# A change to a kernel

A Trainium2 kernel in Tile for eight cores. Each change is traced through the code before it is run; then its result is given, and at the end why.

## The inputs

From the reference program:

~~~python
D_MODEL = 1024
BATCH = 1
SEQ = 2048
DEPTH = 1
MLA_HEADS = 4
MLA_NOPE = 128
MLA_ROPE = 64
MLA_V = 128
Q_LORA = D_MODEL // 4
KV_LORA = D_MODEL // 8
MLA_QK = MLA_NOPE + MLA_ROPE
MLA_WIDTH = MLA_HEADS * MLA_V
DIFF_HEADS = 4
DIFF_D = 64
DIFF_V = 2 * DIFF_D
DIFF_QK_WIDTH = DIFF_HEADS * 2 * DIFF_D
DIFF_WIDTH = DIFF_HEADS * DIFF_V
MIX_WIDTH = MLA_WIDTH + DIFF_WIDTH
IN_WIDTH = Q_LORA + KV_LORA + MLA_ROPE + 2 * DIFF_QK_WIDTH + DIFF_WIDTH
SPLITS = (Q_LORA, Q_LORA + KV_LORA, Q_LORA + KV_LORA + MLA_ROPE,
          Q_LORA + KV_LORA + MLA_ROPE + DIFF_QK_WIDTH,
          Q_LORA + KV_LORA + MLA_ROPE + 2 * DIFF_QK_WIDTH)
D_FF = 4 * D_MODEL
N_BUCKETS = 32
MAX_DISTANCE = 128
ROPE_THETA = 10000.0
EPS = 1e-6
Q_BLOCK = 128
kernel_name = "hybrid_mla_diffattn_encoder_layer"
_drawn_inputs = setup_float32
def setup_float32(seed: int = 0) -> dict:
    key = jax.random.key(0)
    ks = jax.random.split(key, 24)
    f32 = jnp.float32
    def w(k, shape, fan_in):
        return jax.random.normal(k, shape, f32) * fan_in ** -0.5
    def gain(k, shape):
        return 1.0 + 0.02 * jax.random.normal(k, shape, f32)
    L = DEPTH
    return {
        "x": jax.random.normal(ks[0], (BATCH, SEQ, D_MODEL), f32),
        "attn_norm_w": gain(ks[1], (L, D_MODEL)),
        "w_in": w(ks[2], (L, D_MODEL, IN_WIDTH), D_MODEL),
        "q_a_norm_w": gain(ks[3], (L, Q_LORA)),
        "w_uq": w(ks[4], (L, Q_LORA, MLA_HEADS * MLA_QK), Q_LORA),
        "kv_a_norm_w": gain(ks[5], (L, KV_LORA)),
        "w_ukv": w(ks[6], (L, KV_LORA, MLA_HEADS * (MLA_NOPE + MLA_V)), KV_LORA),
        "mla_q_norm_w": gain(ks[7], (L, MLA_QK)),
        "mla_k_norm_w": gain(ks[8], (L, MLA_QK)),
        "diff_q_norm_w": gain(ks[9], (L, DIFF_D)),
        "diff_k_norm_w": gain(ks[10], (L, DIFF_D)),
        "lambda_q1": 0.1 * jax.random.normal(ks[11], (L, DIFF_D), f32),
        "lambda_k1": 0.1 * jax.random.normal(ks[12], (L, DIFF_D), f32),
        "lambda_q2": 0.1 * jax.random.normal(ks[13], (L, DIFF_D), f32),
        "lambda_k2": 0.1 * jax.random.normal(ks[14], (L, DIFF_D), f32),
        "diff_out_norm_w": gain(ks[15], (L, DIFF_V)),
        "w_out": w(ks[16], (L, MIX_WIDTH, D_MODEL), MIX_WIDTH),
        "mlp_norm_w": gain(ks[17], (L, D_MODEL)),
        "w_up": w(ks[18], (L, D_MODEL, D_FF), D_MODEL),
        "w_down": w(ks[19], (L, D_FF, D_MODEL), D_FF),
        "rel_bias": 0.5 * jax.random.normal(ks[20], (N_BUCKETS, DIFF_HEADS), f32),
    }
def setup_float32(seed=0):
    import zlib
    import numpy as np
    out = dict(_drawn_inputs(seed))
    spreads = {}
    factors = {'q_a_norm_w': 8.0,
     'kv_a_norm_w': 8.0,
     'mla_q_norm_w': 8.0,
     'mla_k_norm_w': 8.0,
     'diff_q_norm_w': 4.787,
     'diff_k_norm_w': 4.698,
     'lambda_k2': 2.838,
     'diff_out_norm_w': 27.606,
     'mlp_norm_w': 9.249}
    for name, (base, spread) in spreads.items():
        noise = np.random.default_rng([zlib.crc32(name.encode()), seed]).standard_normal(out[name].shape)
        drawn = base * np.exp(spread * noise) if base else spread * noise
        out[name] = __import__('jax').numpy.asarray(drawn.astype(out[name].dtype))
    for name, factor in factors.items():
        out[name] = (out[name] * factor).astype(out[name].dtype)
    return out
def setup_inputs():
    return {k: jnp.asarray(v).astype(jnp.bfloat16) for k, v in setup_float32(0).items()}
~~~

## The kernel

This version passes the check below. Parts that the changes do not touch are left out, as marked.

~~~python
import itertools
import math
import ml_dtypes
import numpy as np
import concourse.bass as bass
from concourse import mybir
from concourse.libnrt import PhysicalAddress
from concourse.replica_groups import get_dma_mask_from_physical, logical_to_physical_core_id
BF = mybir.dt.bfloat16
HF = mybir.dt.float16
F32 = mybir.dt.float32
AF = mybir.ActivationFunctionType
ALU = mybir.AluOpType
AX = mybir.AxisListType
EPS = 1e-6
ALL = [list(range(8))]
LAM_INIT = 0.2
WA = 640
WB = 896
NWARM = 8
NCOVER = 6
PRE = 99
ET = mybir.EngineType
DK, DV, DQ = 0, 256, 512
KN, KR, VV, QN, QR = 0, 256, 384, 640, 768
def input_shard_spec():
    return {"rel_bias": (None, ("core_a", "core_b"))}
def _bucket(rel):
    ret = np.where(rel > 0, 16, 0)
    n = np.abs(rel)
    large = 8 + (
        np.log(np.maximum(n, 1).astype(np.float32) / np.float32(8))
        / np.float32(math.log(16.0))
        * np.float32(8)
    ).astype(np.int32)
    large = np.minimum(large, 15)
    return ret + np.where(n < 8, n, large)
def _tables():
# ... lines 39 to 43 left out
    for r in range(8):
# ... lines 45 to 53 left out
        for t in range(8):
            for blk in range(2):
                for c in range(4):
                    kt = blk * 4 + c
                    v = 0.0
                    if h == 0 and kt < t - 1:
                        v = 1.0
                    if h == 1 and kt > t + 1:
                        v = -1.0
                    mask[r, t, kt * 128:(kt + 1) * 128] = v
# ... lines 64 to 78 left out
def kernel(tc, ins, outs):
# ... lines 80 to 91 left out
    def bc(ap, shape, axis):
        return ap.unsqueeze(axis).to_broadcast(shape)
    rcm = tc.sbuf_pool(name="rcv", bufs=1, side="right")
    rcv = rcm.__enter__()
    with tc.sbuf_pool(name="pers", bufs=1) as pers, tc.tile_pool(
        name="dr", bufs=1, space=bass.MemoryType.DRAM
    ) as dr:
        ident = pers.tile([128, 128], BF, name="ident")
        identh = pers.tile([128, 128], HF, name="identh")
        eps = pers.tile([128, 1], F32, name="eps")
        nln64 = pers.tile([128, 1], F32, name="nln64")
        gT = pers.tile([128, 32], F32, name="gT")
        wq = pers.tile([128, 4], F32, name="wq")
        near = rcv.tile([128, 384], HF, name="near")
        corner = pers.tile([128, 2, 128], HF, name="corner")
        nlam = pers.tile([128, 1], F32, name="nlam")
        recvA = rcv.tile([128, 8, WA], HF, name="recvA")
        recvB = rcv.tile([128, 8, WB], HF, name="recvB")
        KD = [rcv.tile([128, 2, 2, 8, 64], HF, name=f"KD{m}") for m in range(2)]
        QD = [rcv.tile([128, 2, 8, 64], HF, name=f"QD{m}") for m in range(2)]
        QM = rcv.tile([128, 2, 8, 64], HF, name="QM")
        QRZ = [rcv.tile([128, 2, 8, 64], HF, name=f"QRZ{o}") for o in range(2)]
        send2 = [rcv.tile([64, 8, 260], HF, name=f"send2_{b}") for b in range(2)]
        for b in range(2):
            nc.gpsimd.memset(send2[b][:, :, 256:260], 0.0)
        ssq = [rcv.tile([128, 8], F32, name=f"ssq_{b}") for b in range(2)]
# ... lines 118 to 121 left out
        with tc.psum_pool(name="ps1", bufs=1) as ps1:
            xt = [p1.tile([128, 1024], BF, name=f"xt{t}") for t in range(2)]
            win = p1.tile([128, 8, 1984], BF, name="win")
            w_in = ins["w_in"][0].rearrange("(k p) f -> p k f", p=128)
            rowsA = p1.tile([8, 128], BF, name="rowsA")
            rows = p1.tile([32, 128], BF, name="rows")
# ... lines 128 to 140 left out
            wukv = p1.tile([128, 1024], BF, name="wukv")
            nc.sync.dma_start(out=wukv[:], in_=ins["w_ukv"][0])
            wuq = p1.tile([128, 2, 768], BF, name="wuq")
            nc.sync.dma_start(out=wuq[:], in_=ins["w_uq"][0].rearrange("(k p) f -> p k f", p=128))
            cs = p1.tile([128, 2, 2, 32], F32, name="cs")
            kmask = p1.tile([128, 1024], BF, name="kmask")
            sel = p1.tile([128, 2], F32, name="sel")
            oh = p1.tile([32, 512], BF, name="oh")
            tab = p1.tile([32, 1], BF, name="tab")
            lr = p1.tile([128, 2], BF, name="lr")
            lv = p1.tile([128, 4, 64], BF, name="lv")
# ... lines 152 to 184 left out
            sendA = p1.tile([128, 8, WA], HF, name="sendA")
            sendB = p1.tile([128, 8, WB], HF, name="sendB")
            sA = sendA[:].rearrange("p (g h) f -> p g h f", h=2)
            sB = sendB[:].rearrange("p (g h) f -> p g h f", h=2)
            def gtile(name="gp"):
                return ps1.tile([128, 512], F32, name=name, tag="g", bufs=5)
            def ttile(name="tp"):
                return ps1.tile([128, 1024], HF, name=name, tag="t", bufs=3)
            def gains(lo, hi):
                tp = ps1.tile([128, 1024], BF, name="gtp", tag="t", bufs=3)
                if lo == 0:
                    nc.tensor.transpose(tp[:, 0:8], rowsA[:], ident[0:8, 0:8])
                else:
                    nc.tensor.transpose(tp[:, 0:32], rows[:], ident[0:32, 0:32])
                nc.vector.tensor_copy(out=gT[:, lo:hi], in_=tp[:, lo:hi])
# ... lines 200 to 202 left out
            warm = ps1.tile([128, 512], F32, name="warm", tag="g", bufs=5)
# ... lines 204 to 206 left out
            junk = p1.tile([128, 1024], BF, name="junk")
            xT = p1.tile([128, 8, 256], HF, name="xT")
            rts = [p1.tile([128, 2], F32, name=f"r{t}") for t in range(2)]
            xns = [p1.tile([128, 1024], HF, name=f"xn{t}") for t in range(2)]
# ... lines 211 to 228 left out
            def proj(t, lo, w):
                ps = gtile()
                for k in range(8):
                    nc.tensor.matmul(
                        ps[:, :w], xT[:, k, t * 128:(t + 1) * 128], win[:, k, lo:lo + w], start=(k == 0), stop=(k == 7)
                    )
                return ps
            def dnorm_gen(t, lo):
                ps = proj(t, lo, 512)
                yield
                sq = pw.tile([128, 512], F32, name="sq")
                nc.scalar.activation(out=sq[:], in_=ps[:], func=AF.Square)
                yield
                ss = pw.tile([128, 8], F32, name="ss")
# ... lines 243 to 247 left out
                nrm = pw.tile([128, 512], HF, name="nrm")
# ... lines 249 to 259 left out
                if lo == 960:
                    dst = sA[:, :, 0, DK + t * 128:DK + t * 128 + 128]
                    nc.vector.tensor_copy(out=dst, in_=tp[:, 0:512].rearrange("p (g f) -> p g f", g=4))
                    nc.gpsimd.tensor_copy(out=sA[:, :, 1, DK + (1 - t) * 128:DK + (1 - t) * 128 + 128], in_=dst)
                else:
                    nc.scalar.activation(
                        out=sA[:, :, t, DQ:DQ + 128], in_=tp[:, 0:512].rearrange("p (g f) -> p g f", g=4), func=AF.Copy, scale=wq[:, 2:3]
                    )
            def dv_gen(t):
                ps = proj(t, 1472, 512)
                yield
                dst = sA[:, :, 0, DV + t * 128:DV + t * 128 + 128]
                nc.scalar.activation(out=dst, in_=ps[:].rearrange("p (g f) -> p g f", g=4), func=AF.Copy)
                yield
                nc.vector.tensor_copy(out=sA[:, :, 1, DV + (1 - t) * 128:DV + (1 - t) * 128 + 128], in_=dst)
            def late_gains():
                gains(8, 32)
                nc.vector.tensor_tensor(out=wq[:, 0:1], in0=gT[:, 19:20], in1=gT[:, 20:21], op=ALU.mult)
                nc.vector.tensor_tensor(out=wq[:, 1:2], in0=gT[:, 21:22], in1=gT[:, 22:23], op=ALU.mult)
                nc.vector.tensor_tensor(out=wq[:, 2:3], in0=gT[:, 23:24], in1=gT[:, 24:25], op=ALU.mult)
                nc.vector.tensor_scalar(out=wq[:, 3:4], in0=gT[:, 25:26], scalar1=1.0 - LAM_INIT, scalar2=None, op0=ALU.mult)
                yield
            ckT = p1.tile([128, 2, 384], HF, name="ckT")
            kr32 = [p1.tile([128, 64], F32, name=f"kr32_{t}") for t in range(2)]
            krr = [p1.tile([128, 64], F32, name=f"krr_{t}") for t in range(2)]
            sk = [p1.tile([128, 3], F32, name=f"sk_{t}") for t in range(2)]
            def rope(dst, src, t, n):
                c = cs[:, t, 0, :].unsqueeze(1).unsqueeze(1).to_broadcast([128, n, 2, 32])
                s_ = cs[:, t, 1, :].unsqueeze(1).unsqueeze(1).to_broadcast([128, n, 2, 32])
                a = pw.tile([128, 4, 2, 32], F32, name="ropea")
                b = pw.tile([128, 4, 2, 32], F32, name="ropeb")
                nc.gpsimd.tensor_tensor(out=a[:, :n], in0=src, in1=c, op=ALU.mult)
                nc.gpsimd.tensor_tensor(out=b[:, :n], in0=src, in1=s_, op=ALU.mult)
                nc.gpsimd.tensor_tensor(out=dst[:, :, 0, :], in0=a[:, :n, 0, :], in1=b[:, :n, 1, :], op=ALU.subtract)
                nc.gpsimd.tensor_tensor(out=dst[:, :, 1, :], in0=a[:, :n, 1, :], in1=b[:, :n, 0, :], op=ALU.add)
            def run(gens, width=3, lag=2):
                for _ in stages(gens, width, lag):
                    pass
            def stages(gens, width=3, lag=2):
                todo, act, n = list(gens), [], 0
                while todo or act:
                    if todo and len(act) < width and n % lag == 0:
                        act.append(todo.pop(0))
                    for ge in list(act):
                        if next(ge, "end") == "end":
                            act.remove(ge)
                    n += 1
                    yield n
            def c_gen(t):
# ... lines 309 to 315 left out
                f = pw.tile([128, 2], F32, name="fck")
# ... lines 317 to 321 left out
                ckn = pw.tile([128, 384], HF, name="ckn")
# ... lines 323 to 335 left out
            def bias_gen():
                lrf = p1.tile([128, 4], F32, name="lrf")
# ... lines 338 to 342 left out
                tb = p1.tile([32, 128], BF, name="tb")
# ... lines 344 to 347 left out
                vrep = p1.tile([128, 512], HF, name="vrep")
                nc.vector.tensor_scalar(out=vrep[:], in0=ps[:], scalar1=lrf[:, 3:4], scalar2=8.0, op0=ALU.subtract, op1=ALU.mult)
                scr = dr.tile([128 * 512], HF, name="scr")
# ... lines 351 to 354 left out
                lp = p1.tile([128, 2, 64], F32, name="lp")
                nc.vector.tensor_tensor(out=lp[:], in0=lv[:, 0:4:2, :], in1=lv[:, 1:4:2, :], op=ALU.mult)
                l2 = p1.tile([128, 2], F32, name="l2")
# ... lines 358 to 367 left out
        acm = tc.sbuf_pool(name="att", bufs=2, side="right")
        ap_ = acm.__enter__()
        with tc.psum_pool(name="psA", bufs=1, reuse_waits="tile") as psa:
            wp = mp = mb = None
            wmp, mmp = tc.sbuf_pool(name="wts", bufs=1, reuse_waits="tile"), tc.sbuf_pool(name="mlp", bufs=1, reuse_waits="tile")
            def open_weights():
# ... lines 374 to 378 left out
                for b in range(2):
                    mixT.append(mp.tile([128, 2, 8, 64], HF, name=f"mixT{b}"))
                    xres.append(mp.tile([128, 1024], BF, name=f"xres{b}"))
                    recv2.append(mp.tile([64, 8, 260], HF, name=f"recv2_{b}"))
# ... lines 383 to 387 left out
                wo = wp.tile([128, 8, 1024], BF, name="wo")
                wup = wp.tile([128, 8, 4096], BF, name="wup")
# ... lines 390 to 397 left out
            def stile(name="S"):
                return psa.tile([128, 2, 512], F32, name=name, tag="S", bufs=3)
            def ttile2(dt):
                return psa.tile([128, 1024], dt, name="tp2", tag="t", bufs=1)
            def emit_S(u, o):
                kind, t, m = u["kind"], u["t"], u["m"]
                j, blk = t % 4, t // 4
                s = stile()
                u["S"].append(s)
                rs = slice(2 * j, 2 * j + 2)
                if kind == 0:
                    for b in range(2):
                        nc.tensor.matmul(
# ... lines 411 to 416 left out
                    for b in range(2):
                        nc.tensor.matmul(
                            s[:, b, :], QRZ[o][:, blk, rs, :], recvB[:, :, KR + b * 64:KR + b * 64 + 64], start=False, stop=True
                        )
                else:
                    adds = [[], []]
                    if o == 0:
# ... lines 424 to 433 left out
                    for b in range(2):
                        nc.tensor.matmul(
                            s[:, b, :], QD[m][:, blk, rs, :], KD[m][:, o, b], start=True, stop=(not adds[b])
                        )
                    for b in range(2):
# ... lines 439 to 441 left out
            def emit_nm(u):
                sc = u["sc"]
                nc.vector.tensor_scalar(
                    out=u["mx"][:, 2:3], in0=u["mx"][:, 0:1], scalar1=u["mx"][:, 1:2], scalar2=-sc, op0=ALU.max, op1=ALU.mult
                )
            def emit_exp(u, o):
                nc.scalar.activation(
                    out=u["P"][:, o].transpose([0, 2, 1, 3]),
                    in_=u["S"][o][:].rearrange("p b (r i) -> p b r i", r=8),
                    func=AF.Exp,
                    scale=u["sc"],
                    bias=u["mx"][:, 2:3],
                    accum_out=u["st"][:, u["m"], o:o + 1],
                )
            def recvA_copies():
                for m in range(2):
                    pr = slice(64 * m, 64 * m + 64)
                    src = lambda o: recvA[pr, :, DK + o * 128:DK + o * 128 + 128].rearrange("p r (b i) -> p b r i", b=2)
                    qsrc = recvA[pr, :, DQ:DQ + 128].rearrange("p r (b i) -> p b r i", b=2)
                    nc.vector.tensor_copy(out=KD[m][pr, 0], in_=src(0))
                    if m == 0:
                        nc.vector.tensor_copy(out=QD[m][pr], in_=qsrc)
                    else:
                        nc.scalar.activation(out=QD[m][pr], in_=qsrc, func=AF.Copy)
                    nc.vector.tensor_copy(out=KD[m][pr, 1], in_=src(1))
            def tbank(t):
                if t == 0:
                    return ttile2(HF)
                return psa.tile([128, 512], F32, name="tO", tag="O", bufs=1)[:].bitcast(HF)
            def kv_gen(t):
                knn = pw.tile([128, 512], HF, name="knn")
                krn = pw.tile([128, 4, 2, 64], HF, name="krn")
                ssk = pw.tile([128, 4], F32, name="ssk")
# ... lines 475 to 479 left out
                sq = pw.tile([128, 4, 128], F32, name="sq")
# ... lines 481 to 509 left out
                for h in range(2):
                    o = t if h == 0 else 1 - t
                    pr = slice(64 * o, 64 * o + 64)
                    nc.scalar.activation(out=sB[pr, :, h, KR:KR + 128], in_=tp[pr, 512:1024].rearrange("p (g f) -> p g f", g=4), func=AF.Copy)
                nc.vector.tensor_copy(out=sB[:, :, 1, KN + (1 - t) * 128:KN + (1 - t) * 128 + 128], in_=dst)
                nc.vector.tensor_copy(out=sB[:, :, 1, VV + (1 - t) * 128:VV + (1 - t) * 128 + 128], in_=sB[:, :, 0, VV + t * 128:VV + t * 128 + 128])
            def q_gen(t):
                qnn = pw.tile([128, 512], HF, name="qnn")
                q32 = pw.tile([128, 4, 2, 32], F32, name="q32")
                qrr = pw.tile([128, 4, 2, 2, 32], HF, name="qrr")
# ... lines 520 to 524 left out
                sq = pw.tile([128, 2, 384], F32, name="sqq", bufs=1)
                nc.scalar.activation(out=sq[:], in_=ps[:, :, 0:384], func=AF.Square)
                yield
                ssq = pw.tile([128, 4], F32, name="ssq")
# ... lines 529 to 547 left out
                        in1=bc(ssq[:, 2 * hp:2 * hp + 2], [128, 2, 128], 2),
                        op=ALU.mult,
                    )
                rope(qrr[:, :, 0], q32[:], t, 4)
                nc.gpsimd.tensor_copy(out=qrr[:, :, 1], in_=qrr[:, :, 0])
                yield
                tp = tbank(1)
                for c in range(4):
                    nc.tensor.transpose(tp[:, c * 128:(c + 1) * 128], qnn[:, c * 128:(c + 1) * 128], identh[:])
                yield
                nc.vector.tensor_scalar(out=sB[:, :, t, QN:QN + 128], in0=tp[:, 0:512].rearrange("p (g f) -> p g f", g=4), scalar1=wq[:, 0:1], scalar2=None, op0=ALU.mult)
                yield
                for c in range(4):
                    nc.tensor.transpose(tp[:, 512 + c * 128:512 + (c + 1) * 128], qrr[:, c].rearrange("p d a b -> p (d a b)"), identh[:])
                yield
                nc.scalar.activation(out=sB[:, :, t, QR:QR + 128], in_=tp[:, 512:1024].rearrange("p (g f) -> p g f", g=4), func=AF.Copy, scale=wq[:, 1:2])
            def xb():
                with tc.collective(replica_groups=ALL, shared_outs=[recvB[:]], sems=1, stream="xb") as cc:
                    (sm,) = cc.sems
                    cc.remote_dma_broadcast_einops(recvB[:], sendB[:], remote_sem=sm, rearrange="R p S f -> S p R f")
                    cc.wait_inc(sm, 16, acquire=[recvB[:]])
            def xb2():
                nc.gpsimd.tensor_copy(out=QM[:], in_=recvB[:, :, QN:QN + 128].rearrange("p r (b i) -> p b r i", b=2))
                for o in range(2):
                    pr = slice(64 * o, 64 * o + 64)
                    nc.gpsimd.tensor_copy(out=QRZ[o][pr], in_=recvB[pr, :, QR:QR + 128].rearrange("p r (b i) -> p b r i", b=2))
            pvq = []
            step = {"k": 0, "n": 0}
            avq = []
            done = [0, 0]
            def emit_sum(u):
                st, kind = u["st"], u["kind"]
                if kind == 0 or u["m"] == 1:
                    n = 2 if kind == 1 else 1
                    eng = nc.vector if step["k"] < 3 else nc.gpsimd
                    eng.tensor_tensor(out=st[:, 0:n, 2], in0=st[:, 0:n, 0], in1=st[:, 0:n, 1], op=ALU.add)
            def emit_post(u):
                st, kind = u["st"], u["kind"]
                if kind == 1 and u["m"] == 0:
                    return
                n = 2 if kind == 1 else 1
                nc.vector.reciprocal(st[:, 0:n, 3], st[:, 0:n, 2])
                if kind == 1:
                    u["cf"] = ap_.tile([128, 1], F32, name="cf", bufs=4)
                    eng = nc.vector if step["k"] < 3 else nc.gpsimd
                    eng.tensor_scalar(
                        out=u["cf"][:, 0:1], in0=st[:, 0, 2:3], scalar1=st[:, 1, 3:4], scalar2=nlam[:], op0=ALU.mult, op1=ALU.mult
                    )
            def emit_mix(u):
                if u["kind"] == 0 or u["m"] == 0 or u.get("mixed"):
                    return
                u["mixed"] = True
                P, cf = u["P"], u["cf"]
                nc.vector.tensor_scalar(out=P[:], in0=P[:], scalar1=cf[:, 0:1], scalar2=None, op0=ALU.mult)
                for o in range(2):
                    nc.gpsimd.tensor_tensor(out=P[:, o], in0=P[:, o], in1=u["P0"][:, o], op=ALU.add)
                emit_pv(u, 2, 3 if u["t"] >= 6 else 2)
            def emit_pv(u, d0, d1):
                d = {"P": u["P"], "t": u["t"], "kind": u["kind"], "rl": u["st"][:, 0, 3:4]}
                pvq.append((d, 0, step["k"] + d0))
                pvq.append((d, 1, step["k"] + d1))
            state = {"av": None, "tail": None, "ob": None}
            def emit_av(d):
                kind = d["kind"]
                rv, off = (recvB, VV) if kind == 0 else (recvA, DV)
                if "OB" not in state:
                    state["OB"] = psa.tile([128, 512], F32, name="O", tag="O", bufs=1)
                state["n"] = state.get("n", 0) ^ 1
                d["O"] = state["OB"][:, 128 * state["n"]:128 * state["n"] + 128]
                d["T"] = state["OB"][:, 256 + 128 * state["n"]:384 + 128 * state["n"]]
                for o in range(2):
                    for rr in range(8):
                        nc.tensor.matmul(
                            d["O"], d["PT"][o][:, rr, :], rv[:, rr, off + o * 128:off + o * 128 + 128], start=(o == 0 and rr == 0), stop=(o == 1 and rr == 7)
                        )
                state["ob"] = state["tail"] = d
            def emit_ob():
                d = state["ob"]
                if d is None:
                    return
                state["ob"] = None
                if d["kind"] == 1:
                    j, blk = d["t"] % 4, d["t"] // 4
                    sq = ap_.tile([128, 128], F32, name="osq", bufs=1)
                    nc.scalar.activation(out=sq[:], in_=d["O"], func=AF.Square, scale=d["rl"], accum_out=ssq[blk][:, j:j + 1])
            def emit_tail():
                d = state["tail"]
                if d is None:
                    return
                state["tail"] = None
                t, kind, O = d["t"], d["kind"], d["O"]
                j, blk = t % 4, t // 4
                done[blk] += 1
                for b in range(2):
                    pr = slice(64 * b, 64 * b + 64)
                    dst = send2[blk][:, 2 * j + b, kind * 128:kind * 128 + 128]
                    if kind == 0 and step["k"] < 99:
                        nc.scalar.activation(out=dst, in_=O[pr, :], func=AF.Copy, scale=d["rl"][pr, :])
                    else:
                        nc.vector.tensor_scalar(out=dst, in0=O[pr, :], scalar1=d["rl"][pr, :], scalar2=None, op0=ALU.mult)
            def finish_send(blk):
                q = ssq[blk]
                nc.scalar.activation(out=q[:, 4:8], in_=q[:, 0:4], func=AF.Ln, scale=1.0 / 128, bias=eps[:])
                nc.scalar.activation(out=q[:, 4:8], in_=q[:, 4:8], func=AF.Exp, scale=-0.5)
                for b in range(2):
                    nc.vector.tensor_copy(out=send2[blk][:, b:8:2, 256], in_=q[64 * b:64 * b + 64, 4:8])
            def slot(eng, low=0, tp=None):
                ready = [e for e in pvq if e[2] <= step["k"]]
                if len(ready) > low:
                    pvq.remove(ready[0])
                    d, o, _ = ready[0]
                    if tp is None:
                        tp = ttile2(BF)
                    for rr in range(8):
                        nc.tensor.transpose(tp[:, rr * 128:(rr + 1) * 128], d["P"][:, o, rr].rearrange("p b i -> p (b i)"), ident[:])
                    PT = ap_.tile([128, 8, 128], BF, name="PT", bufs=4)
                    flat = PT[:].rearrange("p a b -> p (a b)")
                    if eng == "v":
                        nc.vector.tensor_copy(out=flat, in_=tp[:, 0:1024])
                    else:
                        nc.scalar.activation(out=flat, in_=tp[:, 0:1024], func=AF.Copy)
                    d.setdefault("PT", []).append(PT)
                    if o == 1:
                        avq.append((d, step["n"]))
            def slot_av():
                if avq and avq[0][1] < step["n"]:
                    emit_av(avq.pop(0)[0])
            def keep_warm(n):
                if "OB" not in state:
                    state["OB"] = psa.tile([128, 512], F32, name="O", tag="O", bufs=1)
                for _ in range(n):
                    nc.tensor.matmul(state["OB"][:, 384:512], identh[:], identh[:], start=True, stop=True)
            def exchange(blk):
                with tc.collective(replica_groups=ALL, shared_outs=[recv2[blk][:]], sems=1, stream=f"x{blk}") as cc:
                    (sm,) = cc.sems
                    cc.remote_dma_broadcast_einops(recv2[blk][:], send2[blk][:], remote_sem=sm, rearrange="R p S f -> S p R f")
                    cc.wait_inc(sm, 16, acquire=[recv2[blk][:]])
            def mixtr(blk):
                r2 = recv2[blk]
                eng = nc.gpsimd if blk == 0 else nc.vector
                eng.tensor_tensor(
                    out=r2[:, :, 128:256], in0=r2[:, :, 128:256], in1=r2[:, :, 256:257].to_broadcast([64, 8, 128]), op=ALU.mult
                )
                yield
                tp = ttile2(HF)
                for kind in range(2):
                    for R in range(8):
                        c0 = kind * 512 + R * 64
                        nc.tensor.transpose(tp[:, c0:c0 + 64], r2[:, R, kind * 128:kind * 128 + 128], identh[0:64, 0:64])
                flat = mixT[blk][:].rearrange("p a b c -> p a (b c)")
                nc.scalar.activation(out=flat[:, 0], in_=tp[:, 0:512], func=AF.Copy)
                nc.vector.tensor_scalar(out=flat[:, 1], in0=tp[:, 512:1024], scalar1=wq[:, 3:4], scalar2=None, op0=ALU.mult)
            x2s, h2Ts, uTs = {}, {}, {}
            def op_gen(blk):
                pool = mp if blk == 0 else mb
                x2 = pool.tile([128, 1024], F32, name=f"x2_{blk}")
                x2s[blk] = x2
                ps = stile("op")
                for n in range(2):
                    for c in range(8):
                        kind, gg = c // 4, c % 4
                        nc.tensor.matmul(ps[:, n, :], mixT[blk][:, kind, 2 * gg:2 * gg + 2, :], wo[:, c, n * 512:(n + 1) * 512], start=(c == 0), stop=(c == 7))
                    yield
                nc.vector.tensor_tensor(out=x2[:], in0=ps[:].rearrange("p a b -> p (a b)"), in1=xres[blk][:], op=ALU.add)
                ss = mp.tile([128, 2], F32, name="mss", bufs=2)
                jk = mp.tile([128, 1024], BF, name="mjk", tag="ur", bufs=2)
                yield
                nc.scalar.activation(out=jk[:], in_=x2[:], func=AF.Square, scale=1.0 / 32, accum_out=ss[:, 0:1])
                nc.scalar.activation(out=ss[:, 0:1], in_=ss[:, 0:1], func=AF.Ln, bias=eps[:])
                nc.scalar.activation(out=ss[:, 1:2], in_=ss[:, 0:1], func=AF.Exp, scale=-0.5)
                yield
                h2 = mp.tile([128, 1024], HF, name="h2", tag="ur", bufs=2)
                nc.vector.tensor_scalar(out=h2[:], in0=x2[:], scalar1=ss[:, 1:2], scalar2=None, op0=ALU.mult)
                yield
                tp = ttile2(HF)
                for k in range(8):
                    nc.tensor.transpose(tp[:, k * 128:(k + 1) * 128], h2[:, k * 128:(k + 1) * 128], identh[:])
                h2T = pool.tile([128, 8, 128], HF, name=f"h2T{blk}")
                nc.vector.tensor_tensor(out=h2T[:], in0=tp[:].rearrange("p (k c) -> p k c", k=8), in1=bc(gT[:, 8:16], [128, 8, 128], 2), op=ALU.mult)
                h2Ts[blk] = h2T
            def up_gen(blk):
                pool = mp if blk == 0 else mb
                uT = pool.tile([128, 32, 128], BF, name=f"uT{blk}")
                uTs[blk] = uT
                for fc in range(4):
                    ps = stile("up")
                    pv_ = ps[:].rearrange("p a (b c) -> p (a b) c", c=128)
                    for q in range(8):
                        for k in range(8):
                            nc.tensor.matmul(pv_[:, q, :], wup[:, k, (fc * 8 + q) * 128:(fc * 8 + q + 1) * 128], h2Ts[blk][:, k, :], start=(k == 0), stop=(k == 7))
                        if q % 2:
                            yield
                    ur = mp.tile([128, 1024], HF, name="ur", tag="ur", bufs=2)
                    nc.scalar.activation(out=ur[:], in_=ps[:].rearrange("p a b -> p (a b)"), func=AF.Relu)
                    nc.vector.tensor_tensor(out=uT[:, fc * 8:(fc + 1) * 8, :].rearrange("p a b -> p (a b)"), in0=ur[:], in1=ur[:], op=ALU.mult)
            DIFF = lambda t: ("d", t)
            MLA = lambda t: ("m", t)
            order = [DIFF(0), DIFF(1)]
            for t in range(5):
                order += [MLA(t), DIFF(t + 2)]
            order += [DIFF(7), MLA(5), MLA(6), MLA(7)]
            units = []
            for kd, t in order:
                if kd == "d":
                    st = None
                    for m in range(2):
                        units.append({"kind": 1, "t": t, "m": m, "sc": 0.125})
                else:
                    units.append({"kind": 0, "t": t, "m": 0, "sc": 192.0 ** -0.5})
            if True:
                rb = stages([kv_gen(0), q_gen(0), kv_gen(1), q_gen(1)], width=4, lag=1)
                for _ in range(PRE):
                    next(rb, None)
                nc.vector.tensor_scalar(out=corner[:, 0, :], in0=near[:, 0:128], scalar1=sel[:, 0:1], scalar2=None, op0=ALU.mult)
                recvA_copies()
                nc.vector.tensor_scalar(out=corner[:, 1, :], in0=near[:, 256:384], scalar1=sel[:, 1:2], scalar2=None, op0=ALU.mult)
                prev = pprev = ppprev = None
                cur = None
                x0 = None
                mg = None
                for k in range(len(units)):
                    step["k"] = k
                    u = units[k] if k < len(units) else None
                    if u is not None:
                        kind, m = u["kind"], u["m"]
                        u["S"] = []
                        u["mx"] = ap_.tile([128, 4], F32, name="mx", bufs=4)
                        u["P"] = ap_.tile([128, 2, 8, 2, 64], BF, name=f"P{kind}{m}", bufs=2 if (kind and not m) else 3)
                        if m == 0:
                            cur = ap_.tile([128, 2, 4], F32, name="st", bufs=6)
                        else:
                            u["P0"] = units[k - 1]["P"]
                        u["st"] = cur
                        emit_S(u, 0)
                    if k == 2:
                        xb2()
                    if pprev is not None:
                        emit_post(pprev)
                    step["n"] += 1
                    slot_av()
                    av = state["ob"] is not None
                    if prev is not None:
                        emit_exp(prev, 0)
                        emit_exp(prev, 1)
                    if prev is not None:
                        emit_sum(prev)
                    if av:
                        emit_tail()
                        emit_ob()
                        slot("a" if k < 20 else "v")
                    else:
                        slot("v")
                    if ppprev is not None:
                        emit_mix(ppprev)
                    if pprev is not None and pprev["t"] >= 6:
                        emit_mix(pprev)
                    if u is not None:
                        emit_S(u, 1)
                        emit_nm(u)
                        if k == 0:
                            for _ in rb:
                                pass
                            xb()
                            wo, wup = open_weights()
                    if mg is not None and k == len(units) - 1:
                        next(mg, None)
                    elif not av or k >= 20:
                        slot("a")
                    else:
                        slot("v", 2)
                    if prev is not None and prev["kind"] == 0:
                        emit_pv(prev, 1, 1)
                    ppprev, pprev = pprev, prev
                    prev = u
                    if k == 3:
                        gate = dr.tile([128, 16], HF, name="gate")
                        nc.sync.dma_start(out=gate[:], in_=QM[:, 0, 0, 0:16])
                        for dst, src in loads:
                            nc.sync.dma_start(out=dst, in_=src)
                    if x0 is None and done[0] == 8:
                        finish_send(0)
                        exchange(0)
                        x0 = k
                        mg = mixtr(0)
                        next(mg)
                for _ in mg:
                    pass
                fill = op_gen(0)
                last = units[-1]
                emit_exp(last, 0)
                emit_exp(last, 1)
                emit_post(pprev if pprev is not last else ppprev)
                emit_sum(last)
                step["k"] = 98
                emit_pv(last, 0, 0)
                step["k"] = 99
                next(fill)
                next(fill)
                posted = False
                while pvq or avq or state["tail"] or state["ob"]:
                    step["n"] += 1
                    if pvq:
                        slot("v")
                    if pvq:
                        tt = psa.tile([128, 2, 1024], BF, name="tpS", tag="S", bufs=3)
                        slot("a", 0, tt[:, 0, :])
                    if not posted:
                        emit_post(last)
                        posted = True
                    slot_av()
                    emit_tail()
                    emit_ob()
                    next(fill, None)
                finish_send(1)
                exchange(1)
            acm.__exit__(None, None, None)
            rcm.__exit__(None, None, None)
            with tc.sbuf_pool(name="mlpB", bufs=1, side="right", reuse_waits="tile") as mb:
                wdn = mb.tile([128, 32, 1024], BF, name="wdn")
                for c in range(8):
                    nc.gpsimd.dma_start(out=wdn[:, c * 4:(c + 1) * 4, :], in_=wd_v[:, c * 4:(c + 1) * 4, :])
                ro = wup[:, :, 0:2048]
                pieces = [(0, 0, 512), (0, 512, 512), (1, 0, 512), (1, 512, 256), (1, 768, 256)]
                def down(blk, lo, w):
                    osb = ro[:, 0, blk * 1024 + lo:blk * 1024 + lo + w]
                    ps = stile("dn")
                    for c in range(32):
                        nc.tensor.matmul(ps[:, 0, 0:w], uTs[blk][:, c, :], wdn[:, c, lo:lo + w], start=(c == 0), stop=(c == 31))
                    nc.vector.tensor_tensor(out=osb, in0=ps[:, 0, 0:w], in1=x2s[blk][:, lo:lo + w], op=ALU.add)
                    return osb
                fill = itertools.chain(fill, up_gen(0))
                for _ in range(NCOVER):
                    next(fill, None)
                for _ in mixtr(1):
                    next(fill, None)
                for _ in op_gen(1):
                    next(fill, None)
                for _ in fill:
                    pass
                for _ in up_gen(1):
                    pass
                msm.__exit__(None, None, None)
                pem = tc.manual_schedule(engines={ET.PE})
                pem.__enter__()
                with tc.collective(replica_groups=ALL, shared_outs=[ro[:, 1:8]], sems=len(pieces), stream="out") as cc:
                    osbs = [down(*p) for p in pieces]
                    pem.__exit__(None, None, None)
                    for arm in tc.SwitchCoreId([ET.Pool, ET.SP], n=256):
                        r = arm.logical % 8
                        node = arm.node_id_4
                        base = logical_to_physical_core_id(arm.logical - r, node)
                        if r == 0:
                            cc.wait_entry_barrier(synchronizes=[ro[:, 1:8]])
                            total = sum(
                                bin(get_dma_mask_from_physical(logical_to_physical_core_id(arm.logical + q, node), base)).count("1")
                                for q in range(1, 8)
                            )
                            for n, (blk, lo, w) in enumerate(pieces):
                                cc.wait_inc(cc.sems[n], total, acquire=[ro[:, 1:8, blk * 1024 + lo:blk * 1024 + lo + w]])
                                for h in range(2):
                                    ob_ = h * 1024 + blk * 512
                                    nc.sync.dma_start(
                                        out=out[ob_:ob_ + 512, lo:lo + w].rearrange("(r i) f -> i r f", r=8),
                                        in_=ro[64 * h:64 * h + 64, :, blk * 1024 + lo:blk * 1024 + lo + w],
                                    )
                        else:
                            pa = PhysicalAddress.from_phys(base, node_id=node)
                            mask = get_dma_mask_from_physical(int(arm) % 128, base)
                            for n, (blk, lo, w) in enumerate(pieces):
                                cc.remote_dma(
                                    ro[:, r, blk * 1024 + lo:blk * 1024 + lo + w],
                                    osbs[n],
                                    remote_sem=cc.sems[n],
                                    pid=pa.pnc,
                                    routing_id=pa.rid,
                                    dma_engine_mask=mask,
                                )
            mmp.__exit__(None, None, None)
            wmp.__exit__(None, None, None)
~~~

## The check

Each version is built for the chip and then run in the instruction-level simulator with its race detector on. The run must end, and the outputs must be finite and agree with the reference within bounds. A version can fail by a data race, a semaphore race, a deadlock, NaN or inf, wrong values, a read of memory that it has not written, or a refusal by the build. The simulator fills memory that was never written with NaN and refuses most reads of bytes that still belong to an earlier tile. Tile gives a tile its slot at its first write; tiles of one tag take their slots in the order in which the code first writes them, while other ready work may be reordered; a deadlock over slots is found when the kernel is built.

## Change 1, to the kernel above

~~~diff
--- before.py
+++ after.py
@@ -745,7 +745,7 @@
             order = [DIFF(0), DIFF(1)]
             for t in range(5):
                 order += [MLA(t), DIFF(t + 2)]
-            order += [DIFF(7), MLA(5), MLA(6), MLA(7)]
+            order = order[:-2] + [DIFF(6), DIFF(7), MLA(4), MLA(5), MLA(6), MLA(7)]
             units = []
             for kd, t in order:
                 if kd == "d":
~~~

### Trace

1. One hunk: `order += [DIFF(7), MLA(5), MLA(6), MLA(7)]` becomes `order = order[:-2] + [DIFF(6), DIFF(7), MLA(4), MLA(5), MLA(6), MLA(7)]`. It touches the order of `units`, and through it the emission of S, P, `st`, `cf`, PT and AV tiles. No shape, semaphore or table changes.

2. Unit indices. The loop leaves [D0, D1, M0, D2, M1, D3, M2, D4, M3, D5, M4, D6]; `[:-2]` drops M4 and D6, which are added back. Before: D5 14-15, M4 16, D6 17-18, D7 19-20, M5-M7 at 21-23. After: D5 14-15, D6 16-17, D7 18-19, M4 20, M5 21, M6 22, M7 23. All 16 heads remain, with 24 units. `P0 = units[k - 1]["P"]` still names the m=0 unit of the same pair.

3. Does `done[0]` still reach 8, so that `mg` is not None? The queue by hand, first trips: D0 mixed at k=4 (ready 6), M0 pushed at k=5 (ready 6). At k=6 both slots take D0; at k=7 AV of D0 and M0's first half; at k=8 M0's second half and D1's first. Middle: k=14 takes M2's second half and D3's first; k=15 AV M2 and D3's second half; k=16 AV D3, M3 first half; k=17 M3 second, D4 first; k=18 AV M3 with its tail. That is eight tails, so `finish_send(0)`, `exchange(0)` and `mixtr(0)` start at k=18. Closed by `done[0] == 8` inside the loop.

4. Is the mix of D6 early enough for `cf`? D6's second unit is 17; at k=19 it is `pprev`, `emit_post(pprev)` writes `cf`, and the `t >= 6` branch mixes after it. Its sum came at k=18. D7 likewise at k=21. `u.get("mixed")` stops a second mix.

5. P tiles of kind 1. `P10` has 2 slots: D7's first exp at k=19 needs D5's, last read by D5's mix at k=18. `P11` has 3: D7's at k=20 needs D4's, whose second transposes are emitted at k=18. Both come earlier in the code. `st` has 6: M7 needs D5's, released by D5's tail at k=21. No stall there.

6. `P00` has 3 slots (`bufs=2 if (kind and not m) else 3`). Writers: M4 at k=21, M5 at k=22, M6 at k=23, M7 at `emit_exp(last, 0)` after the loop. So M7 needs a slot back from M4, M5 or M6. Is any one fully transposed by then?

7. Queue tail by hand. k=18: D4's second half; D5 pushed for 20. k=19: AV D4, nothing ready, D6 pushed for 21 and 22. k=20: both halves of D5. k=21: AV D5, D6 first half; D7 pushed for 23 and 24; second slot empty; M4 pushed for 22. k=22: D6 second half, then M4 first half; M5 pushed for 23. k=23: AV D6; the first slot takes `ready[0]`, which is D7's first half; the second place is `next(mg, None)` because `k == len(units) - 1`. M6 pushed. Left: D7 second, M4 second, M5 two, M6 two. None of M4, M5, M6 is finished.

8. So `emit_exp(last, 0)` waits for M4's second transposes, which come later in the code. Could those run first? The drain's first `slot("v")` takes D7's second half in tag "t". `slot("a", 0, tt[:, 0, :])` takes M4's second half, writing `tpS`, tag "S", 3 slots. "S" first writes in order: M7's two S tiles, `op`, then `tpS`. M7's two are held until `emit_exp(last, ·)` reads them, and `op` holds the third. The S route is therefore a cycle: exp of M7 waits for M4's P, whose transposes wait for a slot held by M7's S.

9. Could `op` free its slot instead? Its reader is the x2 add, reached by the third `next(fill)` at the end of the first drain pass. Before it on VectorE stands `emit_post(last)`, a reciprocal of the sum from `emit_sum(last)`, which reads the accumulators of the blocked exp. VectorE is strict FIFO according to the Trainium skill's PSUM page, so in code order the add is stuck too. `msm` is entered in lines left out; only if VectorE is free to move the add ahead could this escape. The exp, the transposes and the add being kept in code order is what `msm` suggests.

10. Before the change M4 was at 16 and its P was drained long before M7, so only M5, M6 and M7 shared the three slots; the passing version has no such wait.

11. Weighing: data flow and indices hold, and no unordered access appears. The fault met first is the slot cycle between `P00` and tag "S" at the last exp, expected to be found at build. The one reservation is reordering of the x2 add. Forecast: deadlock.

Verdict before the run: it deadlocks (chance of passing: 6 in 100).

### Result

The version deadlocked.

~~~text
concourse.bass_interp.DeadlockException: Deadlock detected!
Tile P00_1541 (needed by I-1610, InstActivation from kernel.py::448) is waiting for a slot of tag 'P00' (without tag= or offset=, a tile's tag is its name) of pool 'att' (bufs=3); all of that tag's slots are held by P00_1402, P00_1443, P00_1499.
Tile tpS_1643 (needed by I-1644, InstMatmult from kernel.py::662) is waiting for a slot of tag 'S' of pool 'psA' (bufs=3); all of that tag's slots are held by S_1543, S_1584, op_1615.
If the tiles on a line above must be live at the same time, raise bufs= for their tag or give some of them another tag.
Core 0, ins I-1611, InstActivation from kernel.py::448 deadlocked waiting for instruction I-1610, InstActivation from kernel.py::448 to start in instruction I-1611
Core 0, ins I-1613, InstTensorTensor from kernel.py::583 deadlocked waiting for instruction I-1610, InstActivation from kernel.py::448 to complete in instruction I-1613
Core 0, ins I-1613, InstTensorTensor from kernel.py::583 deadlocked waiting for instruction I-1611, InstActivation from kernel.py::448 to complete in instruction I-1613
Core 0, ins I-1645, InstMatmult from kernel.py::662 deadlocked waiting for instruction I-1644, InstMatmult from kernel.py::662 to start in instruction I-1645
Core 0, ins I-1646, InstMatmult from kernel.py::662 deadlocked waiting for instruction I-1645, InstMatmult from kernel.py::662 to start in instruction I-1646
Core 0, ins I-1648, InstMatmult from kernel.py::662 deadlocked waiting for instruction I-1647, InstM
~~~

## Trying a fix

Steps 6 to 9 found this: P00_1541 is M7's P, held off by M4 to M6; tpS_1643 is the drain tile meant for M4's second half, held off by M7's S_1543 and S_1584 and by op_1615. M4's second half must be transposed through tag "t" before the last exp.

~~~diff
--- before.py
+++ after.py
@@ -833,4 +833,5 @@
                 for _ in mg:
                     pass
+                slot("v")
                 fill = op_gen(0)
                 last = units[-1]
~~~

With `step["k"]` still 23, D7's second half is due at 24, so the added slot takes M4's second half and frees its P00 slot. No SBUF is added, unlike a fourth P00 buffer of 4 KiB. The new risk is PT: M5's first half becomes the fifth live PT, but its copy waits only for AV M4, which PE reaches without that copy. M4's AV now precedes D7's; both tails use their own record. Chance of passing: 88 in 100.

The patched version passed the check.

The pass confirms that one `slot("v")` at step 23 breaks the cycle and that no second fault stood behind it for the check; it was not run on a chip. The whole change is kept, and D7's second half now follows M4's. "must be transposed" is too strong: a fourth `P00` buffer also breaks the cycle, its SBUF room untested. "waits only for AV M4" omits that copy's own transposes.

## Why change 1 failed

The rule comes from the code and the message: a tile's slot is freed by its last access, here a read, and a writer must not wait for a reader that itself waits for that writer, through data, engine order or another slot. A reader written later in the code is not a fault by itself: in the passing patch M5's first PT copy waits for AV M4, which is written after it and does not need it. Before the change M4 sat at unit 16 and its second half was transposed at k=20, so the slot that M7 takes was free long before the last exp. The patch restores that order for the same slot: the last read of M4's P is written before M7's exp.

On a chip. The build stops while the instructions are being ordered, so no program exists and nothing reaches a chip.

The trace in hindsight. Steps 7 and 8 decided it, and both hold: recounting the queue leaves the same six halves, and the holders in the message match. The patched version rests on step 7 too, since the due times there decide which half the added slot takes. Step 2 misnames what it counts: the 16 are entries of `order`, eight values of `t` for each kind, and not heads; its unit numbers stand. Step 9 rested partly on a guess, since the lines that enter `msm` are left out; `op_1615` still holding its slot settles that the x2 add did not escape. Step 5's checks of `P10` and `P11` also recount correctly. For `st` its k=21 is right, but the last reader of D5's tile is the Square in `emit_ob`, with `scale=d["rl"]`, just after the tail.

To carry over. When units are reordered in a software pipeline, count for each pool tag which tiles hold its slots at each new tile's first write, and whether their final reads are written before or after that write. Where all are written after, follow what those reads wait for, and see whether every chain comes back to the write. Include the drain loop's own slots, such as `tpS` in tag `S`.
